# A change to a kernel

A Trainium2 kernel in Tile. Each change is traced through the code before it is run; then its result is given, and at the end why.

## The inputs

From the reference program:

~~~python
D_MODEL = 1024
BATCH = 1
SEQ = 256
DEPTH = 1
CONV_DIM = 512
CONV_GROUPS = 8
CONV_K = 3
HGRN_HEADS = 4
HGRN_DK = 128
HGRN_DV = 128
HGRN_FDIM = HGRN_HEADS * HGRN_DK
HGRN_VDIM = HGRN_HEADS * HGRN_DV
CHUNK = 32
N_BRANCH = 2
IN_COL_SIZES = (CONV_DIM, CONV_DIM, CONV_DIM,
                HGRN_FDIM, HGRN_FDIM, HGRN_FDIM, HGRN_VDIM, HGRN_VDIM,
                D_MODEL, D_MODEL)
IN_COLS = 3 * CONV_DIM + 3 * HGRN_FDIM + 2 * HGRN_VDIM + N_BRANCH * D_MODEL
N_EXPERTS = 32
TOP_K = 4
D_FF = D_MODEL
SWIGLU_ALPHA = 1.702
SWIGLU_LIMIT = 7.0
MOE_BLOCK = 256
DN_ALPHA = (2.0 * DEPTH) ** 0.25
DN_BETA = (8.0 * DEPTH) ** -0.25
LN_EPS = 1e-5
RMS_EPS = 1e-6
kernel_name = "hybrid_conv_hgrn2_moe_deepnorm_encoder"
_drawn_inputs = setup_inputs
def setup_inputs(seed: int = 0) -> dict:
    key = jax.random.key(seed)
    ks = jax.random.split(key, 20)
    f32 = jnp.float32
    def nrm(k, shape, s):
        return jax.random.normal(k, shape, f32) * s
    return {
        "x": nrm(ks[0], (BATCH, SEQ, D_MODEL), 1.0),
        "w_in": nrm(ks[1], (DEPTH, D_MODEL, IN_COLS), D_MODEL ** -0.5),
        "conv_w": nrm(ks[2], (DEPTH, CONV_K, CONV_DIM), CONV_K ** -0.5),
        "p_a": nrm(ks[3], (DEPTH, CONV_DIM, D_MODEL), CONV_DIM ** -0.5),
        "hgrn_lb_logits": nrm(ks[4], (2, DEPTH + 1, HGRN_FDIM), 0.3),
        "hgrn_norm_w": 1.0 + nrm(ks[5], (DEPTH, HGRN_VDIM), 0.02),
        "p_b": nrm(ks[6], (DEPTH, HGRN_VDIM, D_MODEL), HGRN_VDIM ** -0.5),
        "w_o": nrm(ks[7], (DEPTH, D_MODEL, D_MODEL), D_MODEL ** -0.5 * DN_BETA),
        "ln1_g": 1.0 + nrm(ks[8], (DEPTH, D_MODEL), 0.02),
        "ln1_b": nrm(ks[9], (DEPTH, D_MODEL), 0.02),
        "w_router": nrm(ks[10], (DEPTH, D_MODEL, N_EXPERTS), D_MODEL ** -0.5),
        "b_router": nrm(ks[11], (DEPTH, N_EXPERTS), 0.01),
        "w1": nrm(ks[12], (DEPTH, N_EXPERTS, D_MODEL, 2 * D_FF), D_MODEL ** -0.5),
        "b1": nrm(ks[13], (DEPTH, N_EXPERTS, 2 * D_FF), 0.01),
        "w2": nrm(ks[14], (DEPTH, N_EXPERTS, D_FF, D_MODEL), D_FF ** -0.5 * DN_BETA),
        "b2": nrm(ks[15], (DEPTH, N_EXPERTS, D_MODEL), 0.01),
        "ln2_g": 1.0 + nrm(ks[16], (DEPTH, D_MODEL), 0.02),
        "ln2_b": nrm(ks[17], (DEPTH, D_MODEL), 0.02),
    }
def setup_inputs(seed=0):
    import zlib
    import numpy as np
    out = dict(_drawn_inputs(seed))
    spreads = {}
    factors = {'hgrn_lb_logits': 5.659,
     'hgrn_norm_w': 8.0,
     'b_router': 3.28,
     'b1': 8.0,
     'b2': 8.0,
     'ln2_g': 2.857,
     'ln2_b': 2.874}
    for name, (base, spread) in spreads.items():
        noise = np.random.default_rng([zlib.crc32(name.encode()), seed]).standard_normal(out[name].shape)
        drawn = base * np.exp(spread * noise) if base else spread * noise
        out[name] = __import__('jax').numpy.asarray(drawn.astype(out[name].dtype))
    for name, factor in factors.items():
        out[name] = (out[name] * factor).astype(out[name].dtype)
    return out
~~~

## The kernel

This version passes the check below. Parts that the changes do not touch are left out, as marked.

~~~python
from contextlib import ExitStack
import concourse.bass as bass
import concourse.tile as tile
from concourse import mybir
from concourse._compat import with_exitstack
from concourse.bass import ds
from concourse.masks import make_identity
F32 = mybir.dt.float32
BF16 = mybir.dt.bfloat16
I32 = mybir.dt.int32
U32 = mybir.dt.uint32
F32R = mybir.dt.float32r
AF = mybir.ActivationFunctionType
OP = mybir.AluOpType
AX = mybir.AxisListType
P = 128
T = 256
NT = T // P
DM = 1024
NK = DM // P
NH = 4
CH = 32
NCH = T // CH
NE = 32
TOPK = 4
DFF = 1024
CAP = 64
OFF = 1024.0
NA, NB, NC_, ND = 4, 9, 4, 4
DN_ALPHA = 2.0 ** 0.25
LIMIT = 7.0
SW_ALPHA = 1.702
LN_EPS = 1e-5
RMS_EPS = 1e-6
@with_exitstack
def encoder(ctx: ExitStack, tc: tile.TileContext, x, w_in, conv_w, p_a, lbl, norm_w, p_b, w_o, ln1_g, ln1_b,
# ... lines 37 to 42 left out
    mm = nc.tensor.matmul
    H2 = 2 * P
    const = ctx.enter_context(tc.tile_pool(name="const", bufs=1))
    psum = ctx.enter_context(tc.tile_pool(name="psum", bufs=4, space=bass.MemoryType.PSUM))
    chunks_a = ctx.enter_context(tc.tile_pool(name="chunks_a", bufs=NA, side="right"))
    mix_ctx = ExitStack()
    m1 = mix_ctx.enter_context(tc.tile_pool(name="operands", bufs=1))
    sp = mix_ctx.enter_context(tc.tile_pool(name="split", bufs=3))
    m2_ctx = ExitStack()
    mp = m2_ctx.enter_context(tc.tile_pool(name="mixer", bufs=1))
    rt = ctx.enter_context(tc.tile_pool(name="routing", bufs=1, side="right"))
    chunks_b = ctx.enter_context(tc.tile_pool(name="chunks_b", bufs=NB, side="right"))
    chunks_c = ctx.enter_context(tc.tile_pool(name="chunks_c", bufs=NC_, side="right"))
    def bank(tag, name):
        return psum.tile([P, 512], F32, name=name, tag=tag)
    def rows_chunk(src, k, pool=chunks_a, cuts=1):
        ck = pool.tile([P, 2048], F32, name="ck")
        if k == 1:
            nc.sync.dma_start(ck, src)
            return ck
        v, src = ck.rearrange("p (k f) -> p k f", k=k), src.rearrange("(k p) f -> p k f", p=P)
        for i in range(cuts):
            ks = slice(i * k // cuts, (i + 1) * k // cuts)
            nc.sync.dma_start(v[:, ks], src[:, ks])
        return v
    xs = const.tile([P, NT, DM], F32, name="xs")
    nc.sync.dma_start(xs[:, 0, :], x[0:P, :])
    nc.sync.dma_start(xs[:, 1, :], x[P:T, :])
    xh = m1.tile([P, NK, T], F32R, name="xh", tag="xh")
    xl = m1.tile([P, NK, T], F32R, name="xl", tag="xl")
    yah = m1.tile([P, 4, T], F32R, name="yah", tag="yah")
    yal = m1.tile([P, 4, T], F32R, name="yal", tag="yal")
    ybh = m1.tile([P, 4, T], F32R, name="ybh", tag="ybh")
    ybl = m1.tile([P, 4, T], F32R, name="ybl", tag="ybl")
    NR = 64
    rows = mp.tile([NR, P], F32, name="rows")
    def load_rows():
        nc.sync.dma_start(rows[0:16, :], lbl.rearrange("a l (h d) -> (a l h) d", d=P))
        nc.sync.dma_start(rows[16:28, :], conv_w.rearrange("k (j d) -> (k j) d", d=P))
        nc.sync.dma_start(rows[28:32, :], norm_w.rearrange("a (h d) -> (a h) d", d=P))
        nc.sync.dma_start(rows[32:40, :], ln1_g.rearrange("a (k d) -> (a k) d", d=P))
        nc.sync.dma_start(rows[40:48, :], ln1_b.rearrange("a (k d) -> (a k) d", d=P))
        nc.sync.dma_start(rows[48:56, :], ln2_g.rearrange("a (k d) -> (a k) d", d=P))
        nc.sync.dma_start(rows[56:64, :], ln2_b.rearrange("a (k d) -> (a k) d", d=P))
    ident = const.tile([P, P], F32, name="ident")
    make_identity(nc, ident)
    mhalf = const.tile([P, 2], F32, name="mhalf")
    nc.vector.memset(mhalf, -0.5)
    seg = mp.tile([P, 2 * T], F32, name="seg")
    nc.vector.memset(seg, 1.0)
    nc.vector.memset(seg.rearrange("p (c t) -> p c t", t=CH)[:, :, 0:1], 0.0)
    smask_f = mp.tile([P, 2, NT, CH], F32, name="smask_f")
    nc.vector.memset(smask_f, 1.0)
    for c4 in range(4):
# ... lines 97 to 101 left out
    smask = mp.tile([P, 2, NT, CH], U32, name="smask")
    nc.vector.tensor_copy(smask, smask_f)
    tri = const.tile([P, P], BF16, name="tri")
# ... lines 105 to 109 left out
    ones_sq = const.tile([P, P], BF16, name="ones_sq")
    nc.vector.memset(ones_sq, 1.0)
    iota_e = const.tile([P, NE], F32, name="iota_e")
    nc.gpsimd.iota(iota_e, pattern=[[1, NE]], base=0, channel_multiplier=0, allow_small_or_imprecise_dtypes=True)
    iota_s = const.tile([P, CAP], F32, name="iota_s")
    nc.gpsimd.iota(iota_s, pattern=[[1, CAP]], base=-int(OFF), channel_multiplier=0,
                   allow_small_or_imprecise_dtypes=True)
    ones_row = const.tile([1, P], F32, name="ones_row")
    nc.vector.memset(ones_row, 1.0)
    stack = const.tile([P, NE], F32, name="stack")
# ... lines 120 to 122 left out
    sel = const.tile([96, NE], BF16, name="sel")
    nc.vector.tensor_copy(sel, stack[0:96, :])
    cols = const.tile([P, NR], F32, name="cols")
    lg4 = cols[:, 0:16].rearrange("p (a l h) -> p a l h", a=2, l=2)
    taps = cols[:, 16:28].rearrange("p (k j) -> p k j", k=3)
    nw = cols[:, 28:32]
    g1c, b1c, g2c, b2c = cols[:, 32:40], cols[:, 40:48], cols[:, 48:56], cols[:, 56:64]
    lb = mp.tile([P, 2, NH], F32, name="lb")
    oml = mp.tile([P, 2, NH], F32, name="oml")
    def constants():
        cp = bank("b", "cp")
        nc.tensor.transpose(cp[:, 0:NR], rows, ident[0:NR, 0:NR])
        yield
        nc.vector.tensor_copy(cols, cp[:, 0:NR])
        lmax = mp.tile([P, 2, NH], F32, name="lmax")
        nc.vector.tensor_max(lmax, lg4[:, :, 0], lg4[:, :, 1])
        lex = mp.tile([P, 2, 2, NH], F32, name="lex")
        for l in range(2):
            nc.vector.tensor_sub(lex[:, :, l], lg4[:, :, l], lmax)
        nc.scalar.activation(lex, lex, AF.Exp)
        yield
        lsum = mp.tile([P, 2, NH], F32, name="lsum")
        nc.vector.tensor_add(lsum, lex[:, :, 0], lex[:, :, 1])
        nc.vector.reciprocal(lsum, lsum)
        nc.vector.tensor_mul(lb, lex[:, :, 0], lsum)
        nc.vector.tensor_scalar(oml, lb, -1.0, 1.0, op0=OP.mult, op1=OP.add)
        yield
    def mm3(dst, pairs, start, stop):
        todo = [(st[a], mv[b]) for a, b in ((0, 0), (0, 1), (1, 0)) for st, mv in pairs]
        for i, (st, mv) in enumerate(todo):
            mm(dst, st, mv, start=start and i == 0, stop=stop and i == len(todo) - 1, skip_group_check=True)
    def two_parts(hi, lo, src, eng):
        nc.scalar.copy(hi, src)
        eng.tensor_tensor(lo, src, hi, op=OP.subtract)
    assert (NB, NC_) == (9, 4)
    hold_c = [chunks_c.tile([P, 2048], F32, name="ck") for _ in range(NC_)]
    cc = hold_c[0][:, 0:512].rearrange("p (i t) -> p i t", i=2)
    z = hold_c[0][:, 512:1028].rearrange("p (i t) -> p i t", i=2)
    dgs = hold_c[0][:, 1028:1540].rearrange("p (i n e) -> p i n e", i=2, n=NT)
    qT, gwT = (hold_c[1][:, i * 1024:(i + 1) * 1024].rearrange("p (h t) -> p h t", h=NH) for i in range(2))
    sg = [hold_c[2 + q // 2][:, q % 2 * 1024:(q % 2 + 1) * 1024].rearrange("p (i n t) -> p i n t", i=2, n=2)
          for q in range(4)]
    hold = [chunks_b.tile([P, 2048], F32, name="ck") for _ in range(NB)]
    half_of = lambda n, i: hold[n][:, i * 1024:(i + 1) * 1024]
    dirs = lambda n, i: half_of(n, i).rearrange("p (d h t) -> p d h t", d=2, h=2)
    xx0, sig1, omf, qt, kt, kd, sig0, lf = [dirs(*n) for n in ((0, 0), (0, 1), (1, 0), (3, 0), (3, 1), (4, 0), (8, 0),
                                                              (8, 1))]
    sig, xxs = [sig0, sig1], [xx0, sig0]
    dec = half_of(1, 1).rearrange("p (d t) -> p d t", d=2)
    kns = half_of(4, 1).rearrange("p (i d n e) -> p i d n e", i=2, d=2, n=NT)
    vm = hold[5].rearrange("p (n h c e) -> p n h c e", n=NT, h=2, c=4)
    Ss = [hold[6 + i].rearrange("p (d c e) -> p d c e", d=2, c=NCH) for i in range(2)]
    vs = rt.tile([P, 2, NT, 2, P], F32, name="v", tag="xg")
    cfs = rt.tile([P, 2, 2, NT, CH], F32, name="cf", tag="oneh", bufs=2)
    ybs = [rt.tile([P, NT, P], F32, name="yb", tag=t, bufs=n) for t, n in (("oneh", 2), ("oh", 1))]
    nc.gpsimd.memset(vm, 0.0)
    nc.gpsimd.memset(dgs, 0.0)
    mxh = mxl = None
    op_, held = [], []
    steps, loads, loaded = [], [], []
    later, tasks, parts, last_use = [], [], {}, {}
    def add_load(load):
        loads.append(load)
        return len(loads) - 1
    def add_step(ck, view, shape, products, after=None, tiles=None):
        last_use[ck] = len(steps)
        steps.append((ck, view, shape, products, after, tiles))
    def load_on(n):
        while len(loaded) < len(loads) and (len(loaded) < NA or last_use[len(loaded) - NA] < n):
            loaded.append(loads[len(loaded)]())
    def split(n):
        ck, view, shape, _, _, tiles = steps[n]
        src = view(loaded[ck])
        if tiles:
            hi, lo = tiles()
        else:
            hi = sp.tile([P] + shape, F32R, name="hi")
            lo = sp.tile([P] + shape, F32R, name="lo")
        nc.scalar.copy(hi, src)
        (nc.gpsimd if n % 4 == 3 and n < 56 else nc.vector).tensor_tensor(lo, src, hi, op=OP.subtract)
        parts[n] = (hi, lo)
    ahead, PF = [], [26, 31, 32, 35, 36, 38, 39, 40, 42, 47, 47, 53, 58, 58]
    pools = {"a": chunks_a, "b": chunks_b, "c": chunks_c}
    ring = "b" * NB + "c" * NC_ + "a" * NA + "d" * ND
    turn = [0]
    def slot():
        turn[0] += 1
        return pools[ring[(turn[0] - 1) % len(ring)]]
    def load_w1_part(e, k):
        return rows_chunk(w1[e, k * P:(k + 1) * P, :], 1, slot())
    def load_w2_part(e, q):
        return rows_chunk(w2[e, 2 * q * P:(2 * q + 2) * P, :], 2, slot())
    def load_ahead():
        e, j = divmod(len(ahead), NK + 4)
        ahead.append(load_w1_part(e, j) if j < NK else load_w2_part(e, j - NK))
    def run(first, last):
        for n in range(first, last):
            if n + 2 < len(steps):
# ... lines 221 to 236 left out
    def project(c0, after, natural=False):
        state = {}
        def half(h):
            def products(w, i):
                if h == 0 and i == 0:
                    state["ps"] = bank("a", "pj").rearrange("p (i f) -> p i f", i=2)
                pv = state["ps"]
                s = slice(i * P, (i + 1) * P)
                if natural:
                    pairs = [((xh[:, k, s], xl[:, k, s]), (w[0][:, k - 4 * h, :], w[1][:, k - 4 * h, :]))
                             for k in range(4 * h, 4 * h + 4)]
                else:
                    pairs = [((w[0][:, k - 4 * h, s], w[1][:, k - 4 * h, s]), (xh[:, k, :], xl[:, k, :]))
                             for k in range(4 * h, 4 * h + 4)]
                mm3(pv[:, i, :], pairs, h == 0 and i == 0, h == 1)
            return products
        ck = add_load(lambda: rows_chunk(w_in[:, c0:c0 + H2], NK, cuts=2 if c0 == 1536 else 1))
# ... lines 254 to 256 left out
    def got_q(p):
        def f(ps):
            hs = slice(2 * p, 2 * p + 2)
            nc.scalar.activation(qT[:, hs, :], ps, AF.Sigmoid)
            later.append(lambda: nc.vector.tensor_mul(qT[:, hs, :], qT[:, hs, :], ps))
        return f
    def got_f(p, d):
        def f(ps):
            nc.scalar.activation(sig[p][:, d], ps, AF.Sigmoid)
        return f
    def got_i(p):
        def f(ps):
            nc.vector.tensor_copy(vs[:, p], ps.rearrange("p n (h e) -> p n h e", h=2))
        return f
    def factors(p):
        s = sig[p]
        for d in range(2):
            for h2 in range(2):
                h = 2 * p + h2
                nc.vector.tensor_scalar(s[:, d, h2], s[:, d, h2], oml[:, d, h:h + 1], lb[:, d, h:h + 1], op0=OP.mult,
                                        op1=OP.add)
        yield
        yield
        nc.scalar.activation(lf, s, AF.Ln)
        nc.gpsimd.tensor_scalar(omf, s, -1.0, 1.0, op0=OP.mult, op1=OP.add)
        yield
        yield
        lff = lf.rearrange("p d h t -> p d (h t)")
        nc.vector.tensor_tensor_scan(dec[:, 0, :], seg, lff[:, 0, :], 0.0, op0=OP.mult, op1=OP.add)
        nc.vector.tensor_tensor_scan(dec[:, 1, ::-1], seg, lff[:, 1, ::-1], 0.0, op0=OP.mult, op1=OP.add)
        yield
        yield
        p0, nchk = dec.ap[0], 2 * NCH
        b4 = dec.rearrange("p d (c t) -> p d c t", t=CH)
        bref = bass.AP(tensor=dec.tensor, offset=dec.offset + CH // 2 - 1, ap=[p0, [2 * T + 1, 2], [CH, nchk], [0, CH]])
        blast = bass.AP(tensor=dec.tensor, offset=dec.offset + CH - 1, ap=[p0, [2 * T - CH + 1, 2], [CH, nchk], [0, CH]])
        flat = lambda z: z.rearrange("p d h t -> p (d h t)")
        four = lambda z: z.rearrange("p d h (c t) -> p d (h c) t", t=CH)
        xx = xxs[p]
        nc.vector.tensor_tensor(four(xx), b4, bref, op=OP.subtract)
        nc.gpsimd.tensor_tensor(four(kd), blast, b4, op=OP.subtract)
        yield
        yield
        qb = qT[:, None, 2 * p:2 * p + 2, :].to_broadcast([P, 2, 2, T])
        nc.scalar.activation(flat(qt), flat(xx), AF.Exp)
        yield
        nc.scalar.activation(flat(kt), flat(xx), AF.Exp, scale=-1.0)
        nc.vector.tensor_mul(qt, qt, qb)
        yield
        nc.scalar.activation(flat(kd), flat(kd), AF.Exp)
        nc.vector.tensor_mul(kt, kt, omf)
        yield
        nc.scalar.activation(flat(lf), dec.rearrange("p d t -> p (d t)"), AF.Exp)
        nc.gpsimd.tensor_tensor(kd, kd, omf, op=OP.mult)
        yield
        nc.gpsimd.tensor_tensor(xx, lf, qb, op=OP.mult)
        for c4 in range(4):
            r = slice(c4 * CH, (c4 + 1) * CH)
            nc.vector.tensor_copy(vm[r, :, :, c4, :], vs[r, p])
        yield
    def head(h):
        p, h2 = h // 2, h % 2
        v, qp, eb, dg, kn, S, yb = vs[:, p], xxs[p], lf, dgs[:, h2], kns[:, h2], Ss[h2], ybs[h2]
        sc = bank("b", "sc")[:, 0:2 * NT * CH].rearrange("p (d n t) -> p d n t", d=2, n=NT)
        for d in range(2):
            for tt in range(NT):
# ... lines 323 to 332 left out
        yield
        nc.scalar.copy(kn, kv4)
        nc.vector.copy_predicated(cf, smask, sc)
        for c4 in range(4):
            r = slice(c4 * CH, (c4 + 1) * CH)
            nc.vector.tensor_add(dg[r, :, r], cf[r, 0], cf[r, 1])
        yield
        for i in range(2):
            kvp = []
            for d in range(2):
                tt = i if d == 0 else 1 - i
                kvp.append(bank("b", "kvp").rearrange("p (c e) -> p c e", c=4))
                mm(kvp[d], kn[:, d, tt, :], vm[:, tt, h2, :, :], start=True, stop=True)
            yield
            for n in range(4 * i, min(4 * i + 4, NCH - 1)):
                for d in range(2):
                    step = 1 if d == 0 else -1
                    c = (0 if d == 0 else NCH - 1) + step * n
                    if n == 0:
                        nc.vector.tensor_copy(S[:, d, c + step, :], kvp[d][:, c % 4, :])
                    else:
                        last = c * CH + (CH - 1 if d == 0 else 0)
                        nc.vector.scalar_tensor_tensor(S[:, d, c + step, :], S[:, d, c, :],
                                                       eb[:, d, h2, last:last + 1], kvp[d][:, c % 4, :], op0=OP.mult,
                                                       op1=OP.add)
            yield
        o = bank("b", "o")[:, 0:NT * P].rearrange("p (n e) -> p n e", n=NT)
        for tt in range(NT):
            mm(o[:, tt, :], dg[:, tt, :], v[:, tt, h2, :], start=True, stop=False, skip_group_check=True)
            todo = [(d, tt * 4 + c4) for d in range(2) for c4 in range(4)
                    if (d, tt * 4 + c4) not in ((0, 0), (1, NCH - 1))]
            for d, c in todo:
                c4 = c % 4
# ... lines 366 to 368 left out
        ss = mp.tile([P, NT], F32, name="ss", bufs=2)
        for tt in range(NT):
            nc.scalar.activation(yb[:, tt, :], o[:, tt, :], AF.Square, accum_out=ss[:, tt:tt + 1])
        yield
        nc.vector.tensor_scalar(ss, ss, 1.0 / P, RMS_EPS, op0=OP.mult, op1=OP.add)
        rs = mp.tile([P, NT], F32, name="rs", bufs=2)
        nc.gpsimd.tensor_tensor(rs, ss, mhalf[:, 0:NT], op=OP.pow)
        yield
        for tt in range(NT):
            nc.vector.tensor_scalar(yb[:, tt, :], o[:, tt, :], rs[:, tt:tt + 1], None, op0=OP.mult)
        yield
        tp = bank("b", "ytp")
        for tt in range(NT):
            nc.tensor.transpose(tp[:, tt * P:(tt + 1) * P], yb[:, tt, :], ident)
        yield
        yt = yb.rearrange("p n e -> p (n e)")
        nc.vector.tensor_mul(yt, tp[:, 0:T], gwT[:, h, :])
        yield
        two_parts(ybh[:, h, :], ybl[:, h, :], yt, nc.gpsimd)
    def got_c(p):
        def f(ps):
            nc.scalar.copy(cc, ps)
            nc.gpsimd.memset(z[:, :, 0:1], 0.0)
            nc.gpsimd.memset(z[:, :, T + 1:T + 2], 0.0)
        return f
    def got_h(p):
        def f(ps):
            nc.vector.tensor_mul(z[:, :, 1:T + 1], cc, ps)
            def conv():
                for i in range(2):
                    j = 2 * p + i
                    nc.vector.tensor_scalar(cc[:, i], z[:, i, 0:T], taps[:, 0, j:j + 1], None, op0=OP.mult)
                    for n in (1, 2):
                        nc.vector.scalar_tensor_tensor(cc[:, i], z[:, i, n:n + T], taps[:, n, j:j + 1], cc[:, i],
                                                       op0=OP.mult, op1=OP.add)
            later.append(conv)
        return f
    def got_b(p):
        def f(ps):
            nc.vector.tensor_mul(cc, cc, ps)
            later.append(lambda: two_parts(yah[:, 2 * p:2 * p + 2, :], yal[:, 2 * p:2 * p + 2, :], cc, nc.gpsimd))
        return f
    def got_g(p):
        def f(ps):
            hs = slice(2 * p, 2 * p + 2)
            nc.scalar.activation(gwT[:, hs, :], ps, AF.Sigmoid)
            def silu():
                for i in range(2):
                    h = 2 * p + i
                    nc.vector.scalar_tensor_tensor(gwT[:, h, :], gwT[:, h, :], nw[:, h:h + 1], ps[:, i, :],
                                                   op0=OP.mult, op1=OP.mult)
            later.append(silu)
        return f
    def got_gate(q, i):
        return lambda ps: nc.scalar.activation(sg[q][:, i], ps, AF.Sigmoid)
    wr = const.tile([P, NK, NE], F32, name="wr")
    br_col = mp.tile([NE, 1], F32, name="br_col")
    bsp = const.tile([96, 2 * DM], BF16, name="bsp")
    rrow = const.tile([P, 2, NE], F32, name="rrow")
    def load_small():
        nc.sync.dma_start(wr, w_r.rearrange("(k p) e -> p k e", p=P))
        nc.sync.dma_start(br_col, b_r.rearrange("a e -> e a"))
        yield
    def biases():
        def load(src):
            bf = half_of(2, len(bfs) % 2)[0:96]
            for r in range(3):
                nc.sync.dma_start(bf[r * NE:(r + 1) * NE, :], src)
            return bf
        bfs = []
        for i in range(2):
            bfs.append(load(b1[:, i * DM:(i + 1) * DM]))
        yield
        for i in range(2):
            bf, dst = bfs[i], bsp[:, i * DM:(i + 1) * DM]
            nc.scalar.copy(dst, bf)
            yield
            for n in (2 * NE, NE):
                nc.gpsimd.tensor_tensor(bf[0:n], bf[0:n], dst[0:n], op=OP.subtract)
                yield
                nc.scalar.copy(dst[0:n], bf[0:n])
            yield
    def router_constants():
        gb = cols[:, 32:48].rearrange("p (i k) -> p k i", i=2)
        pe_ = bank("b", "pe_")
        for k in range(NK):
            g = slice(k % 4 * NE, (k % 4 + 1) * NE)
            mm(pe_[g, 0:2], wr[:, k, :], gb[:, k, :], start=k < 4, stop=k >= 4)
        yield
        nc.vector.tensor_tensor(wr, wr, g1c[:, :, None].to_broadcast([P, NK, NE]), op=OP.mult)
        rcol = mp.tile([P, 2], F32, name="rcol")
        nc.vector.tensor_copy(rcol, pe_[:, 0:2])
        nc.vector.tensor_add(rcol[0:NE, 1:2], rcol[0:NE, 1:2], br_col)
        yield
        pr_ = bank("b", "pr_")
        for i in range(2):
            mm(pr_[:, i * NE:(i + 1) * NE], rcol[:, 1 - i:2 - i].to_broadcast([P, P]), stack, start=True, stop=True)
        yield
        nc.vector.tensor_copy(rrow, pr_[:, 0:2 * NE].rearrange("p (i e) -> p i e", i=2))
        yield
    def branch(q, i):
# ... lines 470 to 473 left out
        def products(wp, jj):
            if jj == 0:
                state["ps"] = bank("a", "ab").rearrange("p (i t) -> p i t", i=2)
            s = slice(jj * P, (jj + 1) * P)
            mm3(state["ps"][:, jj, :], [((wp[0][:, k, s], wp[1][:, k, s]), (yh[:, k, :], yl[:, k, :]))
                                        for k in range(4)], jj == 0, True)
        def after():
            nc.vector.tensor_mul(sg[q][:, i], sg[q][:, i], state["ps"])
            if i:
                nc.vector.tensor_tensor(sg[q][:, 0], sg[q][:, 0], sg[q][:, 1], op=OP.add)
                two_parts(mxh[:, 2 * q:2 * q + 2, :], mxl[:, 2 * q:2 * q + 2, :], sg[q][:, 0], nc.vector)
        add_step(branch_ck[i], lambda ck: ck[:, :, (q % 2) * H2:(q % 2 + 1) * H2], [4, H2], products, after)
    branch_ck = {}
    def out_step(k):
        if k % 2 == 0:
            branch_ck["o"] = add_load(lambda: rows_chunk(w_o[k * P:(k + 2) * P, :], 2))
        def products(w, tt):
            if k >= 4:
                if tt:
                    held.append((k, w))
                return
            if k == 0 and tt == 0:
                op_.extend([bank("b", f"op{n}{i}") for i in range(2)] for n in range(NT))
            for i in range(2):
                c, s = slice(i * 512, (i + 1) * 512), slice(tt * P, (tt + 1) * P)
                mm3(op_[tt][i], [((mxh[:, k, s], mxl[:, k, s]), (w[0][:, c], w[1][:, c]))], k == 0, False)
        tiles = None
        if k >= 6:
            tags = ("yah", "yal") if k == 6 else ("ybh", "ybl")
            tiles = lambda: [m1.tile([P, 1024], F32R, name=f"wo{k}{i}", tag=t) for i, t in enumerate(tags)]
        add_step(branch_ck["o"], lambda ck: ck[:, k % 2, :], [1024], products, None, tiles)
# ... lines 505 to 526 left out
    for k in range(NK):
        out_step(k)
    tasks += [[0.5, constants(), 1], [3, load_small(), 2], [7, factors(0), 1], [13.5, head(0), 1],
              [14.5, head(1), 1], [20.5, factors(1), 1], [28, head(2), 1], [29, head(3), 1], [8, biases(), 4],
              [44, router_constants(), 2]]
    ENG = {mybir.EngineType.SP, mybir.EngineType.PE, mybir.EngineType.Activation, mybir.EngineType.DVE,
           mybir.EngineType.Pool}
    with tc.manual_schedule(engines=ENG):
        loaded.append(loads[0]())
        load_rows()
        load_on(0)
        tps = [bank("ab"[kk % 2], "tp").rearrange("p (k t) -> p k t", k=2) for kk in range(NK // 2)]
        for tt in range(NT):
            for k in range(NK):
                nc.tensor.transpose(tps[k // 2][:, k % 2, tt * P:(tt + 1) * P], xs[:, tt, k * P:(k + 1) * P], ident)
        for kk in range(NK // 2):
            two_parts(xh[:, 2 * kk:2 * kk + 2, :], xl[:, 2 * kk:2 * kk + 2, :], tps[kk], nc.vector)
            if kk == 1:
                split(0)
        split(1)
        run(0, n_in)
        mxh = m1.tile([P, NK, T], F32R, name="mxh", tag="xh")
        mxl = m1.tile([P, NK, T], F32R, name="mxl", tag="xl")
# ... lines 550 to 553 left out
    def wo_part(tt, i, part):
        c, s = slice(i * 512, (i + 1) * 512), slice(tt * P, (tt + 1) * P)
        for k, w in part:
            mm3(op_[tt][i], [((mxh[:, k, s], mxl[:, k, s]), (w[0][:, c], w[1][:, c]))], False, k == NK - 1)
    def moe_tile(n):
        shape, dt, bufs = {"g": ([P, 512], F32, 1), "s": ([P, 512], F32, 1), "a": ([P, 512], F32, 1),
                           "aT": ([P, 4, P], F32, 1), "gT": ([P, 2, NT, P], F32, 1),
                           "ys0": ([P, 512], F32, 1), "ys1": ([P, 512], F32, 1),
                           "gated": ([P, NT, 3, CAP], F32, 1), "xg": ([P, NK, 2 * CAP], F32, 1),
                           "oneh": ([P, NT, 2, CAP], F32, 2)}[n]
        return (rt if n in ("xg", "oneh") else ep).tile(shape, dt, name=n, tag=n, bufs=bufs)
    def swiglu(gl, ln):
        g, s, a = moe_tile("g"), moe_tile("s"), moe_tile("a")
        nc.vector.tensor_scalar(g, gl, LIMIT, None, op0=OP.min)
        nc.scalar.activation(s, g, AF.Sigmoid, scale=SW_ALPHA)
        nc.vector.tensor_tensor(g, g, s, op=OP.mult)
        nc.vector.tensor_scalar(a, ln, LIMIT, -LIMIT, op0=OP.min, op1=OP.max)
        nc.vector.scalar_tensor_tensor(a, a, 1.0, g, op0=OP.add, op1=OP.mult)
        return a
    def bias_mm(dst, e, lo, n=512, start=True, **kw):
        mm(dst, sel[:, e:e + 1].to_broadcast([96, CAP]), bsp[:, lo:lo + n], start=start, stop=False, **kw)
    def first_layer(e, xg, c1, aT=None):
        e2 = e % 2
        hb = [bank("a", f"hb{i}") for i in range(2)]
# ... lines 578 to 597 left out
    def norm_factors(stats, tag):
        nf = rt.tile([P, 4], F32, name=f"nf{tag}")
        mu, var, ve, rs = (nf[:, i:i + 1] for i in range(4))
        nc.vector.bn_aggr(nf[:, 0:2], stats)
        nc.vector.tensor_scalar(ve, var, LN_EPS, None, op0=OP.add)
        nc.gpsimd.tensor_tensor(rs, ve, mhalf[:, 0:1], op=OP.pow)
        return mu, rs
    zn = xs
    msk = rt.tile([P, NT, NE], BF16, name="msk")
    mx = rt.tile([P, NT, 8], F32, name="mx")
    oh = rt.tile([P, NT * TOPK, NE], F32, name="oh", tag="oh")
    pos = const.tile([P, NT, NE], F32, name="pos")
    oneh0 = moe_tile("oneh")
    g0 = [None, None]
    def gather0(tt, ks=range(NK)):
        for k in ks:
            if tt == 0 and k % 4 == 0:
                g0[k // 4] = bank("b", f"g0{k}")
            mm(g0[k // 4][:, k % 4 * P:(k % 4 + 1) * P], zn[:, tt, k * P:(k + 1) * P],
               oneh0[:, tt].rearrange("p e s -> p (e s)"), start=tt == 0 and k % 4 == 0, stop=tt == 1,
               skip_group_check=True)
    def route(tt):
        hT = rt.tile([P, NK, P], F32, name="hT", tag="xg")
        st = rt.tile([P, 2, 6], F32, name=f"st1{tt}")
        for i in range(2):
# ... lines 623 to 625 left out
            if i:
                mu, rs = norm_factors(st, f"1{tt}")
                nm = rt.tile([P, 2], F32, name=f"nm{tt}")
# ... lines 629 to 642 left out
        r4 = rt.tile([P, P], F32, name="r4")
# ... lines 644 to 647 left out
        mm(lp, r4, stack, start=True, stop=True)
        lg = rt.tile([P, NE], F32, name="lg")
# ... lines 650 to 654 left out
        ix = rt.tile([P, 8], U32, name="ix")
        nc.vector.max(mx[:, tt, :], lg)
        nc.vector.max_index(ix, mx[:, tt, :], lg)
        ixf = rt.tile([P, TOPK], F32, name="ixf")
# ... lines 659 to 673 left out
    with tc.manual_schedule(engines={mybir.EngineType.PE, mybir.EngineType.DVE}):
# ... lines 675 to 703 left out
        gather0(1)
    def gathered(gp, xg, kk):
        for k4 in range(4):
            k = 4 * kk + k4
            src = gp[:, k4 * P:(k4 + 1) * P]
            if kk:
                nc.scalar.activation(xg[:, k, :], src, AF.Identity, bias=b1c[:, k:k + 1], scale=g1c[:, k:k + 1])
            else:
                nc.vector.tensor_scalar(xg[:, k, :], src, g1c[:, k:k + 1], b1c[:, k:k + 1], op0=OP.mult, op1=OP.add)
    mix_ctx.close()
    ep = ctx.enter_context(tc.tile_pool(name="experts", bufs=1, reuse_waits="tile"))
    pools["d"] = ctx.enter_context(tc.tile_pool(name="chunks_d", bufs=ND, side="right", reuse_waits="tile"))
    acc = ep.tile([P, NT, DM], F32, name="acc")
    for kk in range(2):
        gathered(g0[kk], xg0, kk)
    nxt = (oneh0, xg0)
    gt = const.tile([P, NT, NE], F32, name="gt")
    gov = const.tile([P, NT, NE], F32, name="gov")
    over_i = const.tile([1, 1], I32, name="over_i")
    def gates():
        e4 = rt.tile([P, NT, TOPK], F32, name="e4")
        nc.vector.tensor_tensor(e4, mx[:, :, 0:TOPK], mx[:, :, 0:1].to_broadcast([P, NT, TOPK]), op=OP.subtract)
        nc.scalar.activation(e4, e4, AF.Exp)
        s4 = rt.tile([P, NT], F32, name="s4")
# ... lines 728 to 735 left out
        for tt in range(NT):
            mm(cnt[0:1, 0:NE], ones_sq[:, 0:1], msk[:, tt, :], start=tt == 0, stop=tt == NT - 1)
        over = rt.tile([1, 2], F32, name="over")
# ... lines 739 to 741 left out
    def load_w1(e):
        return [load_w1_part(e, k) if i >= n_ahead else ahead[i] for k, i in ((k, e * 12 + k) for k in range(NK))]
    def load_w2(e):
        return [load_w2_part(e, q) if i >= n_ahead else ahead[i] for q, i in ((q, e * 12 + NK + q) for q in range(4))]
    n_ahead = len(ahead)
    def row_b(cols_, half):
        ps = bank("b", "row_b")
        for k4 in range(4):
            k = half * 4 + k4
            mm(ps[:, k4 * P:(k4 + 1) * P], cols_[:, k:k + 1].to_broadcast([P, P]), ident, start=True, stop=True)
        return ps
    def places(g):
        es = slice(2 * g, 2 * g + 2)
        oneh = moe_tile("oneh")
        nc.vector.tensor_tensor(oneh, iota_s[:, None, None, :].to_broadcast([P, NT, 2, CAP]),
                                pos[:, :, es, None].to_broadcast([P, NT, 2, CAP]), op=OP.is_equal)
        return oneh
    def gather(oneh):
        xg = moe_tile("xg")
        for kk in range(2):
            gp = bank("a", "gthp")
            for k4 in range(4):
                k = 4 * kk + k4
                for tt in range(NT):
                    mm(gp[:, k4 * P:(k4 + 1) * P], zn[:, tt, k * P:(k + 1) * P],
                       oneh[:, tt].rearrange("p e s -> p (e s)"), start=tt == 0, stop=tt == NT - 1)
            gathered(gp, xg, kk)
        return xg
    def weighted(g, oneh):
        es = slice(2 * g, 2 * g + 2)
        gated = moe_tile("gated")
        nc.vector.tensor_tensor(gated[:, :, 0:2], oneh, gt[:, :, es, None].to_broadcast([P, NT, 2, CAP]), op=OP.mult)
        nc.vector.tensor_copy(gated[:, :, 2], gated[:, :, 0])
        return gated
    def scatter_weights(gated):
        tp = bank("b", "gtp").rearrange("p (o n t) -> p o n t", o=2, n=NT)
        for tt in range(NT):
            for o in range(2):
                nc.tensor.transpose(tp[:, o, tt, :], gated[:, tt, o:o + 2].rearrange("p e s -> p (e s)"), ident)
        gT = moe_tile("gT")
        nc.scalar.copy(gT, tp)
        return gT
    def second_layer(e, y, aT, c2, kts=range(NK)):
        for kt in kts:
            hh, j = kt // 4, kt % 4
            for half in range(2):
                ct = half ^ (e % 2)
                mm(y[half][ct * 64:(ct + 1) * 64, :], aT[:, j, hh * 64:(hh + 1) * 64],
                   c2[kt // 2][:, kt % 2, half * 512:(half + 1) * 512], start=kt == 0, stop=kt == NK - 1)
    def outputs(y):
        ys = [moe_tile("ys0"), moe_tile("ys1")]
        for half in range(2):
            nc.scalar.copy(ys[half], y[half])
        return ys
    def combine(g, ys, gT, part):
        for tt, half in [(tt, half) for tt in range(NT) for half in range(2)][part]:
            cb = bank("b", "cb")
            mm(cb, gT[:, half, tt, :], ys[half], start=True, stop=True)
            s = slice(half * 512, (half + 1) * 512)
            if g == 0:
                nc.vector.tensor_copy(acc[:, tt, s], cb)
            else:
                nc.vector.tensor_add(acc[:, tt, s], acc[:, tt, s], cb)
    b2r = ep.tile([NE, DM], F32, name="b2r")
    nc.scalar.dma_start(b2r, b2)
    gmT = ep.tile([NE, T], F32, name="gmT")
    def gates_across():
        gm = rt.tile([P, NT, NE], F32, name="gm", tag="r4")
        nc.vector.tensor_sub(gm, gt, gov)
        tp = bank("b", "gmtp")
        for tt in range(NT):
            nc.tensor.transpose(tp[0:NE, tt * P:(tt + 1) * P], gm[:, tt, :], ident)
        nc.vector.tensor_copy(gmT, tp[0:NE, 0:T])
    def residual(i):
        s = slice(i * 512, (i + 1) * 512)
        g_b, b_b = row_b(g1c, i), row_b(b1c, i)
        for tt in range(NT):
            t = moe_tile("sa"[tt])
            nc.vector.tensor_tensor(t, zn[:, tt, s], g_b, op=OP.mult)
            nc.vector.tensor_tensor(t, t, b_b, op=OP.add)
            nc.vector.scalar_tensor_tensor(acc[:, tt, s], t, DN_ALPHA, acc[:, tt, s], op0=OP.mult, op1=OP.add)
        for tt in range(NT):
            bb = bank("b", "bb")
            mm(bb, gmT[:, tt * P:(tt + 1) * P], b2r[:, s], start=True, stop=True)
            nc.vector.tensor_add(acc[:, tt, s], acc[:, tt, s], bb)
    LAST = NE // 2 - 1
    before = None
# ... lines 829 to 860 left out
    CW = (128,) * 4
    c2b = []
    src = w2[eb_].rearrange("(k p) (h f) -> p k h f", p=P, h=2)
    lo = 0
    for cw in CW:
        nk = 2048 // (2 * cw)
        views = []
        for k0 in range(0, NK, nk):
            assert ring[turn[0] % len(ring)] != "a"
            ck = slot().tile([P, 2048], F32, name="ck").rearrange("p (k h f) -> p k h f", k=nk, h=2)
# ... lines 871 to 877 left out
    gb2, ys = (slot().tile([P, 2048], F32, name="ck").rearrange("p (i f) -> p i f", i=2) for _ in range(2))
# ... lines 879 to 883 left out
        for _ in range(3):
# ... lines 885 to 901 left out
    with tc.If(more > 0):
        with tc.For_i(0, NE, 1) as e:
            gcol = ep.tile([P, NT, 1], F32, name="gcol")
            nc.vector.tensor_copy(gcol, gov[:, :, ds(e, 1)])
            def bias(src, lo, dst):
                r = ep.tile([1, 512], F32, name="br", tag="g")
                nc.sync.dma_start(r, src[ds(e, 1), lo:lo + 512])
                mm(dst, ones_row, r, start=True, stop=False)
            for tt in range(NT):
                hT2 = rt.tile([P, NK, P], F32, name="hT2", tag="xg")
                for kk in range(2):
                    tp = bank("a", "rhtp")
                    for k4 in range(4):
                        k = kk * 4 + k4
                        nc.tensor.transpose(tp[:, k4 * P:(k4 + 1) * P], zn[:, tt, k * P:(k + 1) * P], ident)
                    gathered(tp, hT2, kk)
                hb = [bank("a", f"rb{i}") for i in range(4)]
                for i in range(4):
                    bias(b1, i * 512, hb[i])
                for k in range(NK):
                    ck = rows_chunk(w1[ds(e, 1), k * P:(k + 1) * P, :].rearrange("a p f -> (a p) f"), 1)
                    for i in range(4):
                        mm(hb[i], hT2[:, k, :], ck[:, i * 512:(i + 1) * 512], start=False, stop=k == NK - 1)
                aT2 = rt.tile([P, NK, P], F32, name="aT2", tag="xg")
# ... lines 926 to 944 left out
    st2 = [ep.tile([P, 8, 6], F32, name=f"st2{tt}") for tt in range(NT)]
    def last_layer(c, kts):
        cs = pieces[c]
        for half in range(2):
            h = slice((1 - half) * 64, (2 - half) * 64)
            if kts[0] == 0:
                yb[c].append(bank("b", "yb")[:, 0:CW[c]])
        for kt in kts:
            for half in range(2):
                h = slice((1 - half) * 64, (2 - half) * 64)
                mm(yb[c][half][h, :], aTb[:, kt % 4, kt // 4 * 64:(kt // 4 + 1) * 64], c2b[c][kt][:, half, :],
                   start=kt == 0, stop=kt == NK - 1)
    def last_rows(c):
        nc.scalar.copy(ys[64:P, 0, pieces[c]], yb[c][0][64:P, :])
        nc.vector.tensor_copy(ys[0:64, 1, pieces[c]], yb[c][1][0:64, :])
    def last_combine(c):
        cs, final = pieces[c], c == len(CW) - 1
        for tt in range(NT):
# ... lines 963 to 978 left out
    def last_sum():
        for tt in range(NT):
            cb = bank("a", "cbc").rearrange("p (h f) -> p h f", h=2)[:, :, 0:CW[-1]]
            for half in range(2):
                mm(cb[:, half, :], ident, halves[tt][:, half, pieces[-1]], start=half == 0, stop=False,
                   skip_group_check=True)
            cbs.append(cb)
    yb, cbs = [[] for _ in CW], []
    halves = [acc[:, tt, :].rearrange("p (h f) -> p h f", h=2) for tt in range(NT)]
    def first_pass(tt, s):
        nc.vector.scalar_tensor_tensor(o[tt][:, s], o[tt][:, s], nf[:, 0, tt:tt + 1], gb2[:, 0, s], op0=OP.subtract,
                                       op1=OP.mult)
    def second_pass(tt, s):
        nc.vector.scalar_tensor_tensor(o[tt][:, s], o[tt][:, s], nf[:, 3, tt:tt + 1], gb2[:, 1, s], op0=OP.mult,
                                       op1=OP.add)
        nc.sync.dma_start(out[tt * P:(tt + 1) * P, s], o[tt][:, s])
    with tc.manual_schedule(engines=ENG):
# ... lines 996 to 1006 left out
        nf = ep.tile([P, 4, NT], F32, name="nf2")
        for tt in range(NT):
# ... lines 1009 to 1011 left out
        SP_ = 576
# ... lines 1013 to 1016 left out
        nc.scalar.activation(n, n, AF.Identity, bias=nf[:, 2, 1:2], scale=nf[:, 3, 1:2])
# ... lines 1018 to 1024 left out
_INS = ["x", "w_in", "conv_w", "p_a", "hgrn_lb_logits", "hgrn_norm_w", "p_b", "w_o", "ln1_g", "ln1_b",
        "w_router", "b_router", "w1", "b1", "w2", "b2", "ln2_g", "ln2_b"]
_OUTS = [((1, 256, 1024), "float32")]
def kernel(**inputs):
# ... lines 1029 to 1035 left out
    for name in _INS:
        a = _np.ascontiguousarray(inputs[name])
        arrays[f"in_{name}_dram"] = a
        args.append(nc.dram_tensor(f"in_{name}_dram", a.shape, _mybir.dt.from_np(a.dtype), kind="ExternalInput").ap())
    for i, (shape, dtype) in enumerate(_OUTS):
        dt = _mybir.dt.from_np(_np.dtype(dtype))
        args.append(nc.dram_tensor(f"out_{i}_dram", shape, dt, kind="ExternalOutput").ap())
# ... lines 1043 to 1048 left out
~~~

## The check

Each version is built for the chip and then run in the instruction-level simulator with its race detector on. The run must end, and the outputs must be finite and agree with the reference within bounds. A version can fail by a data race, a semaphore race, a deadlock, NaN or inf, wrong values, a read of memory that it has not written, or a refusal by the build. The simulator fills memory that was never written with NaN and refuses most reads of bytes that still belong to an earlier tile. Tile gives a tile its slot at its first write; tiles of one tag take their slots in the order in which the code first writes them, while other ready work may be reordered; a deadlock over slots is found when the kernel is built.

## Change 1, to the kernel above

~~~diff
--- before.py
+++ after.py
@@ -54,7 +54,7 @@
     chunks_b = ctx.enter_context(tc.tile_pool(name="chunks_b", bufs=NB, side="right"))
     chunks_c = ctx.enter_context(tc.tile_pool(name="chunks_c", bufs=NC_, side="right"))
     def bank(tag, name):
-        return psum.tile([P, 512], F32, name=name, tag=tag)
+        return psum.tile([P, 512], F32, name=name, tag=tag, bufs={"a": 3, "b": 5}[tag])
     def rows_chunk(src, k, pool=chunks_a, cuts=1):
         ck = pool.tile([P, 2048], F32, name="ck")
         if k == 1:
@@ -129,6 +129,7 @@
     g1c, b1c, g2c, b2c = cols[:, 32:40], cols[:, 40:48], cols[:, 48:56], cols[:, 56:64]
     lb = mp.tile([P, 2, NH], F32, name="lb")
     oml = mp.tile([P, 2, NH], F32, name="oml")
+    noml = mp.tile([P, 2, NH], F32, name="noml")
     def constants():
         cp = bank("b", "cp")
         nc.tensor.transpose(cp[:, 0:NR], rows, ident[0:NR, 0:NR])
@@ -146,14 +147,15 @@
         nc.vector.reciprocal(lsum, lsum)
         nc.vector.tensor_mul(lb, lex[:, :, 0], lsum)
         nc.vector.tensor_scalar(oml, lb, -1.0, 1.0, op0=OP.mult, op1=OP.add)
+        nc.vector.tensor_scalar(noml, oml, -1.0, None, op0=OP.mult)
         yield
     def mm3(dst, pairs, start, stop):
         todo = [(st[a], mv[b]) for a, b in ((0, 0), (0, 1), (1, 0)) for st, mv in pairs]
         for i, (st, mv) in enumerate(todo):
             mm(dst, st, mv, start=start and i == 0, stop=stop and i == len(todo) - 1, skip_group_check=True)
-    def two_parts(hi, lo, src, eng):
+    def two_parts(hi, lo, src):
         nc.scalar.copy(hi, src)
-        eng.tensor_tensor(lo, src, hi, op=OP.subtract)
+        nc.vector.tensor_tensor(lo, src, hi, op=OP.subtract)
     assert (NB, NC_) == (9, 4)
     hold_c = [chunks_c.tile([P, 2048], F32, name="ck") for _ in range(NC_)]
     cc = hold_c[0][:, 0:512].rearrange("p (i t) -> p i t", i=2)
@@ -170,12 +172,10 @@
     sig, xxs = [sig0, sig1], [xx0, sig0]
     dec = half_of(1, 1).rearrange("p (d t) -> p d t", d=2)
     kns = half_of(4, 1).rearrange("p (i d n e) -> p i d n e", i=2, d=2, n=NT)
-    vm = hold[5].rearrange("p (n h c e) -> p n h c e", n=NT, h=2, c=4)
     Ss = [hold[6 + i].rearrange("p (d c e) -> p d c e", d=2, c=NCH) for i in range(2)]
     vs = rt.tile([P, 2, NT, 2, P], F32, name="v", tag="xg")
     cfs = rt.tile([P, 2, 2, NT, CH], F32, name="cf", tag="oneh", bufs=2)
     ybs = [rt.tile([P, NT, P], F32, name="yb", tag=t, bufs=n) for t, n in (("oneh", 2), ("oh", 1))]
-    nc.gpsimd.memset(vm, 0.0)
     nc.gpsimd.memset(dgs, 0.0)
     mxh = mxl = None
     op_, held = [], []
@@ -199,7 +199,7 @@
             hi = sp.tile([P] + shape, F32R, name="hi")
             lo = sp.tile([P] + shape, F32R, name="lo")
         nc.scalar.copy(hi, src)
-        (nc.gpsimd if n % 4 == 3 and n < 56 else nc.vector).tensor_tensor(lo, src, hi, op=OP.subtract)
+        nc.vector.tensor_tensor(lo, src, hi, op=OP.subtract)
         parts[n] = (hi, lo)
     ahead, PF = [], [26, 31, 32, 35, 36, 38, 39, 40, 42, 47, 47, 53, 58, 58]
     pools = {"a": chunks_a, "b": chunks_b, "c": chunks_c}
@@ -266,24 +266,26 @@
         return f
     def got_i(p):
         def f(ps):
-            nc.vector.tensor_copy(vs[:, p], ps.rearrange("p n (h e) -> p n h e", h=2))
+            nc.scalar.copy(vs[:, p], ps.rearrange("p n (h e) -> p n h e", h=2))
         return f
     def factors(p):
         s = sig[p]
         for d in range(2):
             for h2 in range(2):
                 h = 2 * p + h2
-                nc.vector.tensor_scalar(s[:, d, h2], s[:, d, h2], oml[:, d, h:h + 1], lb[:, d, h:h + 1], op0=OP.mult,
-                                        op1=OP.add)
-        yield
-        yield
-        nc.scalar.activation(lf, s, AF.Ln)
-        nc.gpsimd.tensor_scalar(omf, s, -1.0, 1.0, op0=OP.mult, op1=OP.add)
+                nc.scalar.activation(lf[:, d, h2], s[:, d, h2], AF.Ln, bias=lb[:, d, h:h + 1],
+                                     scale=oml[:, d, h:h + 1])
         yield
         yield
         lff = lf.rearrange("p d h t -> p d (h t)")
         nc.vector.tensor_tensor_scan(dec[:, 0, :], seg, lff[:, 0, :], 0.0, op0=OP.mult, op1=OP.add)
+        yield
         nc.vector.tensor_tensor_scan(dec[:, 1, ::-1], seg, lff[:, 1, ::-1], 0.0, op0=OP.mult, op1=OP.add)
+        for d in range(2):
+            for h2 in range(2):
+                h = 2 * p + h2
+                nc.scalar.activation(omf[:, d, h2], s[:, d, h2], AF.Identity, bias=oml[:, d, h:h + 1],
+                                     scale=noml[:, d, h:h + 1])
         yield
         yield
         p0, nchk = dec.ap[0], 2 * NCH
@@ -294,8 +296,8 @@
         four = lambda z: z.rearrange("p d h (c t) -> p d (h c) t", t=CH)
         xx = xxs[p]
         nc.vector.tensor_tensor(four(xx), b4, bref, op=OP.subtract)
-        nc.gpsimd.tensor_tensor(four(kd), blast, b4, op=OP.subtract)
-        yield
+        yield
+        nc.vector.tensor_tensor(four(kd), blast, b4, op=OP.subtract)
         yield
         qb = qT[:, None, 2 * p:2 * p + 2, :].to_broadcast([P, 2, 2, T])
         nc.scalar.activation(flat(qt), flat(xx), AF.Exp)
@@ -307,12 +309,9 @@
         nc.vector.tensor_mul(kt, kt, omf)
         yield
         nc.scalar.activation(flat(lf), dec.rearrange("p d t -> p (d t)"), AF.Exp)
-        nc.gpsimd.tensor_tensor(kd, kd, omf, op=OP.mult)
-        yield
-        nc.gpsimd.tensor_tensor(xx, lf, qb, op=OP.mult)
-        for c4 in range(4):
-            r = slice(c4 * CH, (c4 + 1) * CH)
-            nc.vector.tensor_copy(vm[r, :, :, c4, :], vs[r, p])
+        nc.vector.tensor_mul(kd, kd, omf)
+        yield
+        nc.vector.tensor_mul(xx, lf, qb)
         yield
     def head(h):
         p, h2 = h // 2, h % 2
@@ -337,24 +336,26 @@
             r = slice(c4 * CH, (c4 + 1) * CH)
             nc.vector.tensor_add(dg[r, :, r], cf[r, 0], cf[r, 1])
         yield
+        kvp = [bank("b", "kvp").rearrange("p (n d e) -> p n d e", n=NT, d=2) for _ in range(4)]
+        for tt in range(NT):
+            for d in range(2):
+                for c4 in range(4):
+                    r = slice(c4 * CH, (c4 + 1) * CH)
+                    mm(kvp[c4][:, tt, d, :], kn[r, d, tt, :], v[r, tt, h2, :], start=True, stop=True,
+                       skip_group_check=True)
+        yield
         for i in range(2):
-            kvp = []
-            for d in range(2):
-                tt = i if d == 0 else 1 - i
-                kvp.append(bank("b", "kvp").rearrange("p (c e) -> p c e", c=4))
-                mm(kvp[d], kn[:, d, tt, :], vm[:, tt, h2, :, :], start=True, stop=True)
-            yield
             for n in range(4 * i, min(4 * i + 4, NCH - 1)):
                 for d in range(2):
                     step = 1 if d == 0 else -1
                     c = (0 if d == 0 else NCH - 1) + step * n
+                    kv = kvp[c % 4][:, c // 4, d, :]
                     if n == 0:
-                        nc.vector.tensor_copy(S[:, d, c + step, :], kvp[d][:, c % 4, :])
+                        nc.scalar.copy(S[:, d, c + step, :], kv)
                     else:
                         last = c * CH + (CH - 1 if d == 0 else 0)
                         nc.vector.scalar_tensor_tensor(S[:, d, c + step, :], S[:, d, c, :],
-                                                       eb[:, d, h2, last:last + 1], kvp[d][:, c % 4, :], op0=OP.mult,
-                                                       op1=OP.add)
+                                                       eb[:, d, h2, last:last + 1], kv, op0=OP.mult, op1=OP.add)
             yield
         o = bank("b", "o")[:, 0:NT * P].rearrange("p (n e) -> p n e", n=NT)
         for tt in range(NT):
@@ -375,7 +376,7 @@
         nc.gpsimd.tensor_tensor(rs, ss, mhalf[:, 0:NT], op=OP.pow)
         yield
         for tt in range(NT):
-            nc.vector.tensor_scalar(yb[:, tt, :], o[:, tt, :], rs[:, tt:tt + 1], None, op0=OP.mult)
+            nc.scalar.activation(yb[:, tt, :], o[:, tt, :], AF.Copy, scale=rs[:, tt:tt + 1])
         yield
         tp = bank("b", "ytp")
         for tt in range(NT):
@@ -384,7 +385,7 @@
         yt = yb.rearrange("p n e -> p (n e)")
         nc.vector.tensor_mul(yt, tp[:, 0:T], gwT[:, h, :])
         yield
-        two_parts(ybh[:, h, :], ybl[:, h, :], yt, nc.gpsimd)
+        two_parts(ybh[:, h, :], ybl[:, h, :], yt)
     def got_c(p):
         def f(ps):
             nc.scalar.copy(cc, ps)
@@ -397,7 +398,7 @@
             def conv():
                 for i in range(2):
                     j = 2 * p + i
-                    nc.vector.tensor_scalar(cc[:, i], z[:, i, 0:T], taps[:, 0, j:j + 1], None, op0=OP.mult)
+                    nc.scalar.activation(cc[:, i], z[:, i, 0:T], AF.Copy, scale=taps[:, 0, j:j + 1])
                     for n in (1, 2):
                         nc.vector.scalar_tensor_tensor(cc[:, i], z[:, i, n:n + T], taps[:, n, j:j + 1], cc[:, i],
                                                        op0=OP.mult, op1=OP.add)
@@ -406,7 +407,7 @@
     def got_b(p):
         def f(ps):
             nc.vector.tensor_mul(cc, cc, ps)
-            later.append(lambda: two_parts(yah[:, 2 * p:2 * p + 2, :], yal[:, 2 * p:2 * p + 2, :], cc, nc.gpsimd))
+            later.append(lambda: two_parts(yah[:, 2 * p:2 * p + 2, :], yal[:, 2 * p:2 * p + 2, :], cc))
         return f
     def got_g(p):
         def f(ps):
@@ -444,7 +445,7 @@
             nc.scalar.copy(dst, bf)
             yield
             for n in (2 * NE, NE):
-                nc.gpsimd.tensor_tensor(bf[0:n], bf[0:n], dst[0:n], op=OP.subtract)
+                nc.vector.tensor_tensor(bf[0:n], bf[0:n], dst[0:n], op=OP.subtract)
                 yield
                 nc.scalar.copy(dst[0:n], bf[0:n])
             yield
@@ -481,7 +482,7 @@
             nc.vector.tensor_mul(sg[q][:, i], sg[q][:, i], state["ps"])
             if i:
                 nc.vector.tensor_tensor(sg[q][:, 0], sg[q][:, 0], sg[q][:, 1], op=OP.add)
-                two_parts(mxh[:, 2 * q:2 * q + 2, :], mxl[:, 2 * q:2 * q + 2, :], sg[q][:, 0], nc.vector)
+                two_parts(mxh[:, 2 * q:2 * q + 2, :], mxl[:, 2 * q:2 * q + 2, :], sg[q][:, 0])
         add_step(branch_ck[i], lambda ck: ck[:, :, (q % 2) * H2:(q % 2 + 1) * H2], [4, H2], products, after)
     branch_ck = {}
     def out_step(k):
@@ -527,7 +528,7 @@
     for k in range(NK):
         out_step(k)
     tasks += [[0.5, constants(), 1], [3, load_small(), 2], [7, factors(0), 1], [13.5, head(0), 1],
-              [14.5, head(1), 1], [20.5, factors(1), 1], [28, head(2), 1], [29, head(3), 1], [8, biases(), 4],
+              [16, head(1), 1], [20.5, factors(1), 1], [28, head(2), 1], [30.5, head(3), 1], [8, biases(), 4],
               [44, router_constants(), 2]]
     ENG = {mybir.EngineType.SP, mybir.EngineType.PE, mybir.EngineType.Activation, mybir.EngineType.DVE,
            mybir.EngineType.Pool}
@@ -540,7 +541,7 @@
             for k in range(NK):
                 nc.tensor.transpose(tps[k // 2][:, k % 2, tt * P:(tt + 1) * P], xs[:, tt, k * P:(k + 1) * P], ident)
         for kk in range(NK // 2):
-            two_parts(xh[:, 2 * kk:2 * kk + 2, :], xl[:, 2 * kk:2 * kk + 2, :], tps[kk], nc.vector)
+            two_parts(xh[:, 2 * kk:2 * kk + 2, :], xl[:, 2 * kk:2 * kk + 2, :], tps[kk])
             if kk == 1:
                 split(0)
         split(1)
@@ -915,7 +916,7 @@
                         k = kk * 4 + k4
                         nc.tensor.transpose(tp[:, k4 * P:(k4 + 1) * P], zn[:, tt, k * P:(k + 1) * P], ident)
                     gathered(tp, hT2, kk)
-                hb = [bank("a", f"rb{i}") for i in range(4)]
+                hb = [bank("b", f"rb{i}") for i in range(4)]
                 for i in range(4):
                     bias(b1, i * 512, hb[i])
                 for k in range(NK):
~~~

### Trace

1. The diff in order.
- `bank`: tag "a" gets 3 PSUM slots and "b" gets 5, where each had 4.
- `noml`: a new [P, 2, 4] tile in `mp`, written in `constants`.
- `two_parts` and `split`: the subtraction is always on the Vector engine.
- `vm` (`hold[5]`) and its memset go.
- `got_i`: the copy moves to the Scalar engine.
- `factors`: Ln takes scale and bias per head; `omf` is computed by Identity; two subtractions and two products move to Vector; yields shift.
- `head`: four `kvp` banks from 32-row matmuls; the first state copy and the `yb` scaling move to Scalar.
- `conv` uses a Scalar Copy; the `biases` subtraction moves to Vector.
- Head 1 starts at 16 and head 3 at 30.5.
- The overflow loop's `rb` banks move to tag "b".

2. PSUM total. 3 + 5 = 8 slots of [P, 512] F32, 2 KiB each: exactly the 8 banks. At the start `tps` takes two "a" and two "b", which fits 3 and 5. `op_` takes four "b" and now leaves one.

3. Who writes `noml` before it is read? `nc.vector.tensor_scalar(noml, oml, -1.0, None, op0=OP.mult)` follows the write of `oml` in `constants`, a task at 0.5. `factors(0)` is a task at 7. At 32 bytes per partition the growth is trivial.

4. Algebra of `factors`. Formerly s became lb + oml·s in place, lf was its Ln and omf = 1 − s. Now lf = Ln(oml·s + lb) straight from the sigmoid, and omf = noml·s + oml = (1 − lb) − oml·s. The two forms are equal. Scale and bias are [P, 1] columns, which the Trainium skill gives ACTIVATE as per-partition operands. The Ln argument is at least lb, a two-way softmax share, so it stays positive.

5. Is s overwritten before `omf` reads it? For p=0, s is `sig0` = `hold[8]` half 0, and xx is `xx0` = `hold[0]` half 0. For p=1, s is `sig1` = `hold[0]` half 1, and xx is `sig0`. lf is half 1 of `hold[8]`. No output of one pair lies on its own s.

6. Timing of `factors`, taking the third task number 1 as half a step per segment. Old offsets: affine 0, Ln 1, scans 2, subtractions 3, qt 4, kt 4.5, kd 5, lf 5.5, xx 6. New: Ln 0, first scan 1, second scan and omf 1.5, xx 2.5, kd 3, qt 3.5, kt 4, kd 4.5, lf 5, xx 5.5. The pair ends at 12.5, before head 0 at 13.5. The first read of qT moves from 11.5 to 11, and for p=1 from 25 to 24.5. Projection order is partly left out, but `cuts=2 if c0 == 1536` singles out the first q block as an early load. A half-step advance is a small open risk for p=1.

7. Can head 1, now later, meet `factors(1)` at 20.5? Head 1's scores come at 16 and its states, which read `eb` = lf, at about 17.5 and 18. `factors(1)` writes lf at 20.5. Tile orders the overlap of accesses, and the program order gives the right values.

8. The new matmul. `mm(kvp[c4][:, tt, d, :], kn[r, d, tt, :], v[r, tt, h2, :], start=True, stop=True, ...)`: both operands lie on partitions 0–31, 32–63, 64–95 or 96–127, with K = 32, M = 128 and N = 128. The skill's TensorE page lists 0/32/64/96 as tile starts. Each bank holds 2·2·128 = 512 fp32, a full bank.

9. Do different row tiles collide in one bank? The skill's PSUM page warns that different row tiles cannot write one bank at once. Here c4 selects both the row tile and the bank: c4=0 writes only `kvp[0]`, c4=3 only `kvp[3]`. Within one bank all four products share a row tile. The repeated `start=True` clears written-bits of the whole bank, but no region accumulates, so no partial sum is lost.

10. Indices of the state loop. n=0: d=0 gives c=0, so `kvp[0][:, 0, 0]`; d=1 gives c=7, so `kvp[3][:, 1, 1]`. n=3: c=3 and c=4, so `kvp[3][:, 0, 0]` and `kvp[0][:, 1, 1]`. n=6: c=6 and c=1, so `kvp[2][:, 1, 0]` and `kvp[1][:, 0, 1]`. The old tt was i for d=0 and 1−i for d=1, which is c // 4 in each case. The old `vm` was v restricted to 32 rows per block with zeros elsewhere, so the 32-row product is the same sum.

11. Could the four `kvp` banks deadlock tag "b"? Head 0: scores at 13.5, `kn` at 14, kvp at 14.5, states at 15 and 15.5, o at 16. Head 1's scores begin at 16, when head 0's kvp have had their last read. At 17 head 1 takes four, while head 0's o is still held; 4 + 1 = 5. At 18 head 0 wants `ytp`: 4 + 1 = 5 again, and by 18.5 head 1's kvp are read out. Under the old start 14.5 head 1's `sc` and `ktp` would have met head 0's four kvp, 6 over 5, so `ktp` would likely have had to wait for their last read; the task starts avoid that. Heads 2 and 3 keep the same distance of 2.5. Lines 323–332 are left out, but any yield there shifts both heads alike.

12. `hold[5]` is still created but never written. A slot comes at first write, so it holds none; the next `chunks_b` load finds a slot sooner. No printed line reads `hold[5]` now that `vm` has gone. Waits only loosen.

13. Scalar moves. `AF.Copy` with `scale=rs[:, tt:tt + 1]` reads PSUM o and writes `yb`; `conv` does likewise into `cc[:, i]`, with `taps` as scale, after the product has read `cc`. Scalar may read PSUM and take a pointer scale. `got_i` copies PSUM to SBUF in F32. The operations moved from Pool to Vector keep their operands, and Tile tracks the new engine.

14. Tag "a" at 3. Projections use one bank per two steps and `later` closures read it soon after; `gthp` rotates, and `cbc` takes two in `last_sum`. The body of `first_layer` and the `y` banks are left out. In the loop four `rb` would not fit in 3 and now use "b", with one over; lines 926–944 are left out. No printed line shows a cycle.

15. Weighing. No certain fault is found. The riskiest new access is the 32-row matmul into `kvp`, closed by `kvp[c4]` matching bank to row tile, with the starts 16 and 30.5 keeping the banks within five. What remains is slot pressure in unseen code and the earlier read of qT. The forecast is a pass.

Verdict before the run: it passes the check (chance of passing: 83 in 100).

### Result

The version passed the check.

## Why change 1 passed

A near version deadlocked:

~~~text
DeadlockException: Deadlock detected!
Tile rb3_6687 (needed by I-6699, InstMatmult from kernel.py::910) is waiting for a slot of tag 'a' of pool 'psum' (bufs=3); all of that tag's slots are held by rb0_6684, rb1_6685, rb2_6686.
Tile ck_6724 (needed by I-6725, InstDMACopy from kernel.py::61) is waiting for a slot of tag 'ck' (without tag= or offset=, a tile's tag is its name) of pool 'chunks_a' (bufs=4); all of that tag's slots are held by ck_6700, ck_6706, ck_6712, ck_6718.
If the tiles on a line above must be live at the same time, raise bufs= for their tag or give some of them another tag.
  line 1044, in kernel: with _tile.TileContext(nc) as tc:
~~~

From that version to this one:

~~~diff
--- before.py
+++ after.py
@@ -917,5 +917,5 @@
                         nc.tensor.transpose(tp[:, k4 * P:(k4 + 1) * P], zn[:, tt, k * P:(k + 1) * P], ident)
                     gathered(tp, hT2, kk)
-                hb = [bank("a", f"rb{i}") for i in range(4)]
+                hb = [bank("b", f"rb{i}") for i in range(4)]
                 for i in range(4):
                     bias(b1, i * 512, hb[i])
~~~

The easiest place to break is the overflow loop's accumulators. `hb = [bank("b", f"rb{i}") for i in range(4)]` makes four tiles. `for i in range(4): bias(b1, i * 512, hb[i])` opens all four with `start=True`, and `stop=k == NK - 1` closes them only after the last `k`. So all four are live at once, and their tag needs at least four slots.

The change cuts tag "a" to 3 and raises "b" to 5. The one differing line puts the four on "b", with one slot over. The near version kept them on "a". Its message shows rb3 waiting while rb0, rb1 and rb2 hold all of bufs=3.

The second wait likely follows from the first. Each weight chunk feeds a product into every `hb[i]`, rb3 included, so the four `ck` tiles stay held and the next load finds none free in `chunks_a`.

The rule that decides is slot capacity against simultaneous lifetimes; it comes from the message and the code. In the kernel before the change, `bufs=4` gave tag "a" exactly four slots. The near version's deadlock was found while building, so nothing reached a chip.

The trace in hindsight. The forecast was right. Step 14 decided it: "four `rb` would not fit in 3 and now use "b", with one over", which the near version's message confirms. Step 1 miscounts one item: in `factors` only one subtraction moves to Vector, the one into `kd`, since the one into `xx` was already on `nc.vector`; the verdict does not rest on it. Step 15 named the `kvp` matmul as the riskiest access, while the near version broke at the accumulators. Steps 6 and 11 rested on a guess of half a step per segment, since `run` is partly left out; step 14 rested partly on the left-out bodies of `first_layer` and the overflow loop. The pass settles, for the build and simulator, the doubts on slots for `kvp`, on the earlier read of qT and on the unseen users of both tags. Behaviour on a chip: not run.

To carry over. When a change splits PSUM slots unevenly between tags, count for each tag the tiles opened before any of them closes, in rarely taken branches such as an overflow loop too, and compare that with the tag's new count.
